# A change to a kernel

A Trainium2 kernel in Tile. Each change is traced through the code before it is run; then its result is given, and at the end why.

## The inputs

From the reference program:

~~~python
D_MODEL = 1024
BATCH = 1
SEQ = 512
DEPTH = 2
GRID_W = 64
CTX_LEN = 256
N_EVEN = (DEPTH + 1) // 2
N_ODD = DEPTH // 2
H_A = 4
DK_A = 128
DV_A = 128
H_B = 4
DK_B = 64
DV_B = 128
CONV_W = 3
CHUNK = 32
MIX_W = H_A * DV_A + H_B * DV_B
N_HEADS_C = 8
N_KV_C = 2
GROUP_C = N_HEADS_C // N_KV_C
HEAD_DIM = 128
AXIS_DIM = HEAD_DIM // 2
Q_BLOCK = 128
ROPE_THETA = 10000.0
D_QKV_C = (N_HEADS_C + 2 * N_KV_C) * HEAD_DIM
D_FF = ((8 * D_MODEL // 3 + 255) // 256) * 256
AB_SPLIT = (H_A * DK_A, H_A * DV_A, H_A * DV_A, H_A * DK_A, H_A * DK_A,
            2 * H_B * DK_B, H_B * DV_B, H_B * DV_B, 4 * H_B)
D_AB_IN = sum(AB_SPLIT)
kernel_name = "hybrid_hgrn2_mlstm_gqa_prefix_dit"
_drawn_inputs = setup_inputs
def setup_inputs(seed: int = 0) -> dict:
    key = jax.random.key(seed)
    ks = jax.random.split(key, 20)
    f32 = jnp.float32
    def nrm(k, shape, s):
        return jax.random.normal(k, shape, f32) * s
    ig_b = nrm(ks[11], (N_EVEN, 2, H_B), 0.01)
    fg_b = jnp.linspace(3.0, 6.0, H_B, dtype=f32) + nrm(ks[12], (N_EVEN, 2, H_B), 0.01)
    return {
        "x": nrm(ks[0], (BATCH, SEQ, D_MODEL), 1.0),
        "c": nrm(ks[1], (BATCH, D_MODEL), 1.0),
        "ctx": nrm(ks[2], (BATCH, CTX_LEN, D_MODEL), 1.0),
        "c_ctx": nrm(ks[3], (D_MODEL,), 1.0),
        "ada_w": nrm(ks[4], (DEPTH, D_MODEL, 6 * D_MODEL), 0.5 * D_MODEL ** -0.5),
        "ada_b": nrm(ks[5], (DEPTH, 6 * D_MODEL), 0.02),
        "norm_g": 1.0 + nrm(ks[6], (DEPTH, 4, D_MODEL), 0.02),
        "ffn_w_in": nrm(ks[7], (DEPTH, D_MODEL, 2 * D_FF), D_MODEL ** -0.5),
        "ffn_w_out": nrm(ks[8], (DEPTH, D_FF, D_MODEL), D_FF ** -0.5),
        "ab_w_in": nrm(ks[9], (N_EVEN, D_MODEL, D_AB_IN), D_MODEL ** -0.5),
        "ab_conv": nrm(ks[10], (N_EVEN, CONV_W, 2 * H_B * DK_B), CONV_W ** -0.5),
        "ab_gate_b": jnp.stack([ig_b, fg_b], axis=2).reshape(N_EVEN, 4, H_B),
        "hgrn_lb": nrm(ks[13], (2, DEPTH + 1, H_A * DK_A), 0.1),
        "ab_out_g": 1.0 + nrm(ks[14], (N_EVEN, MIX_W), 0.02),
        "ab_w_out": nrm(ks[15], (N_EVEN, MIX_W, D_MODEL), MIX_W ** -0.5),
        "attn_w_qkv": nrm(ks[16], (N_ODD, D_MODEL, D_QKV_C), D_MODEL ** -0.5),
        "attn_qk_g": 1.0 + nrm(ks[17], (N_ODD, 2, HEAD_DIM), 0.02),
        "attn_w_out": nrm(ks[18], (N_ODD, N_HEADS_C * HEAD_DIM, D_MODEL), (N_HEADS_C * HEAD_DIM) ** -0.5),
    }
def setup_inputs(seed=0):
    import zlib
    import numpy as np
    out = dict(_drawn_inputs(seed))
    spreads = {}
    factors = {'norm_g': 2.846, 'hgrn_lb': 5.124, 'ab_out_g': 8.0, 'attn_qk_g': 8.0}
    for name, (base, spread) in spreads.items():
        noise = np.random.default_rng([zlib.crc32(name.encode()), seed]).standard_normal(out[name].shape)
        drawn = base * np.exp(spread * noise) if base else spread * noise
        out[name] = __import__('jax').numpy.asarray(drawn.astype(out[name].dtype))
    for name, factor in factors.items():
        out[name] = (out[name] * factor).astype(out[name].dtype)
    return out
~~~

## The kernel

This version passes the check below. Parts that the changes do not touch are left out, as marked.

~~~python
from contextlib import ExitStack
import numpy as np
import concourse.bass as bass
import concourse.tile as tile
from concourse import mybir
from concourse._compat import with_exitstack
F32 = mybir.dt.float32
F32R = mybir.dt.float32r
BF16 = mybir.dt.bfloat16
I32 = mybir.dt.int32
AF = mybir.ActivationFunctionType
ALU = mybir.AluOpType
AX = mybir.AxisListType
PSUM = bass.MemoryType.PSUM
DRAM = bass.MemoryType.DRAM
P = 128
D = 1024
KD = D // P
CTX = 256
LAT = 512
T = CTX + LAT
NT = T // P
DFF = 2816
NF = DFF // P
EPS = 1e-6
WB = 6
RB = 3
EB = 3
NPJ = 10
NT3 = 9
GRID_W = 64
STEPS = (1, 1, 2, 3, 4)
L1D = 2
QB = 3
PRB = 3
# ... lines 36 to 55 stand in the diff
    c[:, C_RST:C_RST + T] = (np.arange(T) % 32 != 0)[None, :]
    pos = np.arange(LAT)
    inv = np.power(np.float32(10000.0), -np.arange(0, 64, 2, dtype=np.float32) / np.float32(64)).astype(np.float32)
    ang = np.stack([(pos // GRID_W).astype(np.float32)[:, None] * inv,
                    (pos % GRID_W).astype(np.float32)[:, None] * inv], axis=1)
    cos, sin = np.cos(ang), np.sin(ang)
    cosf = np.concatenate([cos, cos], axis=-1).reshape(LAT, P)
    sinf = np.concatenate([-sin, sin], axis=-1).reshape(LAT, P)
    rope = np.stack([cosf, sinf], axis=0).astype(np.float32)
    return c, rope
SB = 1
SA = (0, 0)
SC = 3
SD = 2
L1E = 3
PI = 3
FB = "3sTSTsTSTT" + "aasAASbsbBSBccCC" * 3 + "aaAAbbBBccCC"
A0 = (2, 2, 2)
A1 = (3, 3, 2)
A2 = (2, 1, 2)
ND = 2
VL, QF, OT = 3, 3, (0, 7, 9, 11)
YC = 704
HALVES = ((slice(0, 512),) * 2, (slice(512, 1024),) * 2)
class Net:
    def __init__(self, ctx, tc, ins, out, dbg=None):
        self.ctx, self.tc, self.nc = ctx, tc, tc.nc
        self.i, self.out = ins, out
        self.dbg_out = dbg or {}
        self.n = 0
    def nm(self, s):
        self.n += 1
        return f"{s}_{self.n}"
    def dbg(self, name, ap, sl=None):
        if name in self.dbg_out:
            dst = self.dbg_out[name]
            self.nc.sync.dma_start(dst if sl is None else dst[sl], ap)
    def pool(self, ctx, name, bufs=1, space=None):
        kw = {"reuse_waits": "tile"} if space is None else {"space": space}
        return ctx.enter_context(self.tc.tile_pool(name=name, bufs=bufs, **kw))
    def psa(self):
        return self.ps_a.tile([P, 1024], F32, tag="psa", name=self.nm("psa"))
    def psb(self):
        return self.ps_b.tile([P, 512], F32, tag="psb", name=self.nm("psb"))
    def psc(self):
        return self.ps_c.tile([P, 512], F32, tag="psc", name=self.nm("psc"))
    def wload(self, src, m, n):
        raw = self.wpool.tile([P, m, n], F32, tag="raw", name=self.nm("raw"), bufs=RB)
        self.nc.sync.dma_start(raw, src)
        return raw
    def wsplit(self, dst_pool, tag, src, m, n, scale=None, bufs=None, raw=None):
        nc = self.nc
        if raw is None:
            raw = self.wload(src, m, n)
# ... lines 110 to 120 left out
    def w_main(self, src, m, n, scale=None):
        return self.wsplit(self.wpool, "w", src, m, n, scale, bufs=WB)
    def w_ext(self, src, m, n, scale=None):
        return self.wsplit(self.xpool, "wx", src, m, n, scale, bufs=self.xbufs)
    def w_more(self, src, m, n, scale=None):
        return self.wsplit(self.ypool, "wy", src, m, n, scale, bufs=2)
# ... lines 127 to 129 left out
    def proj_t(self, ps, wh, wl, hh, hl, segs=SEG, nk=KD):
        mm = self.nc.tensor.matmul
        if len(segs) > 1 and max(n for _, _, n in segs) == 256:
            for sg in segs:
                self.proj_t(ps, wh, wl, hh, hl, (sg,), nk)
            return
        for k in range(nk):
            for st, movs in ((wh, (hh, hl)), (wl, (hh,))):
                for mi, mv in enumerate(movs):
                    first = k == 0 and st is wh and mi == 0
                    last = k == nk - 1 and st is wl
                    for o, t0, n in segs:
                        mm(ps[:, o:o + n], st[:, k, :], mv[:, k, t0:t0 + n], start=first, stop=last)
# ... lines 143 to 145 left out
    def proj_n(self, ws, hT, pair):
        mm = self.nc.tensor.matmul
        ps = self.psa()
        hh, hl = hT
        for t in range(2):
            o = ps[:, t * 512:t * 512 + 256]
            t0 = (2 * pair + t) * P
            for k in range(KD):
                wh, wl = ws[k // 4]
                for j, (a, b) in enumerate(((hh, wh), (hh, wl), (hl, wh))):
# ... lines 156 to 194 left out
    def constants(self):
        nc, work = self.nc, self.work
        self.cst = work.tile([P, C_W - P], F32, tag="cst", name="cst", bufs=1)
# ... lines 198 to 200 left out
        nc.sync.dma_start(self.cst, self.i["cst"][:, P:C_W])
        st = self.wpool.tile([P, 1024], F32, tag="raw", name="cst2", bufs=RB)
        nc.sync.dma_start(st[:, 0:C_ALL - C_W], self.i["cst"][:, C_W:])
        r = 0
        for ap, n in ((self.i["hgrn_lb"].rearrange("d j (h p) -> (d j h) p", p=P), 24),
                      (self.i["ab_conv"].rearrange("e w (b p) -> (e w b) p", p=P), 12),
                      (self.i["ab_out_g"].rearrange("e (k p) -> (e k) p", p=P), 8)):
            nc.sync.dma_start(st[r:r + n, 512:512 + P], ap)
            r += n
        ps = self.psb()
        nc.tensor.transpose(ps[:, :r], st[:r, 512:512 + P], self.ident[:r, :r])
        nc.vector.tensor_copy(self.par[:, 80:80 + r], ps[:, :r])
        nc.vector.tensor_copy(self.ident_r, self.ident)
        for d, c in enumerate((C_NF, C_NR)):
            nc.vector.tensor_copy(self.neg_r[d], st[:, c - C_W:c - C_W + P])
        nc.vector.tensor_copy(self.i2_r, st[:, C_I2 - C_W:C_I2 - C_W + 64])
        for n in range(4):
            r0 = C_I2 - C_W + 32 * (n // 2) + 2 * (n % 2)
            nc.vector.tensor_copy(self.selp[:, n, :].rearrange("p (h c) -> p h c", h=2),
                                  st[:, r0:r0 + 2].unsqueeze(2).broadcast_to([P, 2, 64]))
    def params(self):
        nc = self.nc
        ps = self.psb()
# ... lines 224 to 253 left out
    def ada(self, l, kind, acc=None):
# ... lines 255 to 296 left out
        pt = self.psb()
# ... lines 298 to 309 left out
    def gate_tile(self, pool, l, which, v):
        g = pool.tile([P, D], F32, tag="G", name=self.nm("G"), bufs=1)
        self.nc.gpsimd.dma_start(g, self.gates[(l, which)][v:v + 1, :].broadcast_to([P, D]))
        return g
    def new_h(self):
        h = self.hpool.tile([P, KD, T], F32R, tag="h", name=self.nm("hh"), bufs=2)
        l = self.hpool.tile([P, KD, T], F32R, tag="h", name=self.nm("hl"), bufs=2)
        return h, l
    def modulate_pair(self, l, kind, pair, xn, hT, c0=None, keep=None, k2s=range(KD // 2)):
# ... lines 319 to 321 left out
        hh, hl = hT
        for k2 in k2s:
            ps = self.psb()
# ... lines 325 to 329 left out
            ks = slice(2 * k2, 2 * k2 + 2)
# ... lines 331 to 336 left out
            if keep is None:
                ho, lo = hh[:, ks, c0:c0 + 256], hl[:, ks, c0:c0 + 256]
# ... lines 339 to 347 left out
    def begin(self, opool, pool, res):
# ... lines 349 to 351 left out
        self.hT = hh, hl = self.new_h()
        raw = opool.tile([P, NT, D], F32, tag="oall", name="xraw", bufs=1)
        self.prow = self.wpool.tile([P, 1024], F32, tag="raw", name="prow", bufs=RB)
        for r, name in enumerate(("c", "c_ctx")):
            nc.gpsimd.dma_start(self.prow[8 * r:8 * r + 8, 0:P], self.i[name].rearrange(
                "o (k p) -> (o k) p" if r == 0 else "(k p) -> k p", p=P))
        nc.scalar.dma_start(self.ident, self.i["cst"][:, C_ID:C_ID + P])
        nc.gpsimd.dma_start(self.prow[0:64, P:2 * P], self.i["norm_g"].rearrange("l i (k p) -> (l i k) p", p=P))
        nc.gpsimd.dma_start(self.prow[64:80, P:2 * P], self.i["ada_b"][0, 0:2 * D].rearrange("(k p) -> k p", p=P))
        for i in range(NT):
            nc.sync.dma_start(raw[:, i, :], self.x_rows(i))
        rooms = [lambda: self.t3("ada0", (P, 3, 256))] * 9 + [lambda: self.v4("ada0", (P, 3, 256))] * 4
        rooms += [lambda d=d: self.work.tile([P, 3, 256], F32, tag=f"at{d}", name=self.nm("ada0"), bufs=1) for d in range(2)]
# ... lines 365 to 381 left out
        for i in range(NT):
# ... lines 383 to 391 left out
        with ExitStack() as cx:
            self.behind(cx, [cv.ins])
            ps = self.psb()
# ... lines 395 to 401 left out
        xt = [pool.tile([P, T], F32, tag="pj", name=self.nm("xt"), bufs=self.npj) for _ in range(KD)]
# ... lines 403 to 410 left out
        def modulate(k):
            t = xt[k]
            for v, sl in ((1, slice(0, CTX)), (0, slice(CTX, T))):
                nc.vector.tensor_scalar(t[:, sl], t[:, sl], self.ab[:, 0, 0, v, k:k + 1], self.ab[:, 0, 1, v, k:k + 1],
                                        ALU.mult, ALU.add)
            ca = nc.scalar.copy(hh[:, k, :], t)
            cv = nc.vector.tensor_tensor(hl[:, k, :], t, hh[:, k, :].bitcast(F32), ALU.subtract)
            self.begun = [ca.ins, cv.ins]
        last = None
        for what in FB:
            with ExitStack() as cx:
                self.behind(cx, [last] if last else [])
                if what == "3":
                    pa = [self.psa()[:, ALL] for _ in range(2)]
                    pt = [self.psb()[:, :384] for _ in range(2)]
                    for i in range(NT):
# ... lines 427 to 432 left out
                    nc.vector.tensor_copy(xt[2][:, 384:T], pt[1])
                    wsplit(0, [])
                elif what == "T":
                    k = 3 + n["T"]
                    pt = [self.psb()[:, :384] for _ in range(2)]
                    for i in range(NT):
                        last = turn(pt[i // 3][:, i % 3 * P:i % 3 * P + P], k, i)
                    nc.scalar.copy(xt[k][:, 0:384], pt[0])
                    nc.vector.tensor_copy(xt[k][:, 384:T], pt[1])
# ... lines 442 to 451 left out
                elif what == "S":
# ... lines 453 to 456 left out
                    for q in range(2):
# ... lines 458 to 460 left out
                        else:
                            nc.vector.scalar_tensor_tensor(
                                self.ab[:, 0, 0, :, k], o[q], b0[:, KD + k:KD + k + 1],
                                self.par[:, 16 + k:17 + k].broadcast_to([P, 2]), ALU.add, ALU.mult)
# ... lines 465 to 470 left out
                else:
# ... lines 472 to 474 left out
                    if d not in z:
                        z[d] = [self.psb()[:, 0:w] for _, _, w in self.SEG] if d == 2 else self.psa()
                    wh, wl = early[d]
                    for j, (st, mv) in enumerate(((wh, hl),) if lo else ((wh, hh), (wl, hh))):
                        for q, (o, t0, w) in enumerate(self.SEG):
                            dst = z[d][q] if d == 2 else z[d][:, o:o + w]
                            last = mm(dst, st[:, k, :], mv[:, k, t0:t0 + w], start=k == 0 and j == 0 and not lo,
# ... lines 482 to 484 left out
        with ExitStack() as cx:
# ... lines 486 to 489 left out
            for q, (_, t0, w) in enumerate(self.SEG):
# ... lines 491 to 499 left out
    def pj(self, n, shape=(P, T), dt=F32):
        return self.work.tile(list(shape), dt, tag="pj", name=self.nm(n), bufs=self.npj)
    def t3(self, n, shape=(P, T), dt=F32):
# ... lines 503 to 520 left out
    def project_v(self, c0, g, dst):
        ws = self.natural_w(self.i["ab_w_in"][0], c0 + g * 256)
        for pair in range(3):
            ps = self.proj_n(ws, self.hT, pair)
            for hh in range(2):
                self.nc.scalar.copy(dst(pair, 2 * g + hh), ps[:, :, hh * P:(hh + 1) * P])
# ... lines 527 to 536 left out
    def norm_head(self, head):
        nc = self.nc
        o = self.oall[:, :, head * P:(head + 1) * P]
        sq = self.t3("sq", (P, NT, P))
        nc.scalar.activation(sq, o, AF.Square, scale=float(P) ** -0.5)
        ms = self.small.tile([P, NT], F32, tag="ms6", name=self.nm("ms6"), bufs=2)
        nc.vector.tensor_reduce(ms, sq, AX.X, ALU.add)
        r = self.rstd(ms, NT)
        nc.vector.tensor_tensor(o, o, r.unsqueeze(2).broadcast_to([P, NT, P]), ALU.mult)
    def hgrn_scan(self, h, pr):
        nc = self.nc
        q = pr["q"]
        rst = self.cst[:, C_RST - P:C_RST - P + T]
        t3 = self.t3
        keep = {}
        for d in range(2):
# ... lines 553 to 565 left out
            nc.vector.tensor_tensor(bm.rearrange("p (c t) -> p c t", t=32), bv,
                                    bv[:, :, mid:mid + 1].broadcast_to([P, 24, 32]), ALU.subtract)
            qe1 = t3("qe1")
            nc.scalar.activation(qe1, bm, AF.Exp)
            nc.vector.tensor_tensor(qe1, qe1, q, ALU.mult)
            ke1 = bm
            nc.scalar.activation(ke1, bm, AF.Exp, scale=-1.0)
            nc.vector.scalar_tensor_tensor(ke1, sn, oml, ke1, ALU.mult, ALU.mult)
            qe2 = t3("qe2")
            nc.scalar.activation(qe2, b, AF.Exp)
            dec = self.small.tile([P, 24], F32, tag="dec", name=self.nm("dec"), bufs=2)
            nc.vector.tensor_copy(dec, qe2.rearrange("p (c t) -> p c t", t=32)[:, :, last])
            nc.vector.tensor_tensor(qe2, qe2, q, ALU.mult)
            ke2 = t3("ke2")
            nc.vector.tensor_tensor(ke2.rearrange("p (c t) -> p c t", t=32),
                                    bv[:, :, last:last + 1].broadcast_to([P, 24, 32]), bv, ALU.subtract)
            nc.scalar.activation(ke2, ke2, AF.Exp)
            nc.vector.scalar_tensor_tensor(ke2, sn, oml, ke2, ALU.mult, ALU.mult)
            dv = dec.rearrange("p (i c) -> p i c", c=4)
            pre = self.small.tile([P, NT, 4], F32, tag="pre", name=self.nm("pre"), bufs=2)
            suf = self.small.tile([P, NT, 4], F32, tag="suf", name=self.nm("suf"), bufs=2)
            s64 = self.small.tile([P, NT, 4], F32, tag="s64", name=self.nm("s64"), bufs=2)
            dt = self.small.tile([P, NT], F32, tag="dt", name=self.nm("dt"), bufs=2)
            nc.gpsimd.memset(pre, 1.0)
            nc.gpsimd.memset(suf, 1.0)
            nc.gpsimd.memset(s64, 1.0)
            nc.vector.tensor_copy(s64[:, :, 0], dv[:, :, 1])
            nc.vector.tensor_copy(s64[:, :, 3], dv[:, :, 2])
            nc.vector.tensor_copy(pre[:, :, 1], dv[:, :, 0])
            nc.vector.tensor_copy(suf[:, :, 2], dv[:, :, 3])
            nc.vector.tensor_tensor(pre[:, :, 2], dv[:, :, 0], dv[:, :, 1], ALU.mult)
            nc.vector.tensor_tensor(suf[:, :, 1], dv[:, :, 3], dv[:, :, 2], ALU.mult)
            nc.vector.tensor_tensor(pre[:, :, 3], pre[:, :, 2], dv[:, :, 2], ALU.mult)
            nc.vector.tensor_tensor(suf[:, :, 0], suf[:, :, 1], dv[:, :, 1], ALU.mult)
            nc.vector.tensor_tensor(dt, pre[:, :, 3], dv[:, :, 3], ALU.mult)
            sq, sk = (pre, suf) if d == 0 else (suf, pre)
            def c32(ap):
                return ap.rearrange("p (c t) -> p c t", t=32)
            def bc(s):
                return s.rearrange("p i c -> p (i c)").unsqueeze(2).broadcast_to([P, 24, 32])
            q128 = t3("q128")
            nc.vector.tensor_tensor(c32(q128), c32(qe2), bc(sq), ALU.mult)
            k128 = b
            nc.vector.tensor_tensor(c32(k128), c32(ke2), bc(sk), ALU.mult)
            qh, kh = (2, 0) if d == 0 else (0, 2)
            qk64 = t3("qk64", (P, 2, NT, 64))
            q64, k64 = qk64[:, 0], qk64[:, 1]
            for dst, src, c in ((q64, qe2, qh), (k64, ke2, kh)):
                nc.vector.tensor_tensor(
                    dst.rearrange("p i (c t) -> p i c t", t=32),
                    src.rearrange("p (i c t) -> p i c t", c=4, t=32)[:, :, c:c + 2, :],
                    s64[:, :, c:c + 2].unsqueeze(3).broadcast_to([P, NT, 2, 32]), ALU.mult)
            yield
            kn = t3("kn")
            for g in range(2):
                pk = self.psb()
                for j in range(3):
                    i = 3 * g + j
                    nc.tensor.transpose(pk[:, j * P:(j + 1) * P], k128[:, i * P:(i + 1) * P], self.ident)
                nc.scalar.copy(kn[:, g * 384:(g + 1) * 384], pk[:, :384])
            order = [0, 1, 2, 3, 4, 5] if d == 0 else [1, 0, 5, 4, 3, 2]
            st = t3("st", (P, NT, P))
            va = self.va[h]
            for g in range(2):
                pu = self.psb()
                for n in range(3 * g, min(3 * g + 3, 5)):
                    i = order[n]
                    u = pu[:, (n - 3 * g) * P:(n - 3 * g + 1) * P]
                    nc.tensor.matmul(u, kn[:, i * P:(i + 1) * P], va[:, i, :], start=True, stop=True)
                for n in range(3 * g, min(3 * g + 3, 5)):
                    i = order[n]
                    u = pu[:, (n - 3 * g) * P:(n - 3 * g + 1) * P]
                    if n == 0:
                        nc.vector.tensor_copy(st[:, order[1], :], u)
                    else:
# ... lines 641 to 666 stand in the diff
        nc.vector.tensor_tensor(ats, self.at[0].rearrange("p i t -> p (i t)"),
                                self.at[1].rearrange("p i t -> p (i t)"), ALU.add)
        for g in range(2):
            po = self.psb()
            for j in range(3):
                i = 3 * g + j
                seq = [(ats[:, i * P:(i + 1) * P], self.va[h][:, i, :])]
                for d in range(2):
                    if i != (0, 1)[d]:
                        q128, st = keep[d]
                        seq.append((q128[:, i * P:(i + 1) * P], st[:, i, :]))
                for n, (a, v) in enumerate(seq):
                    nc.tensor.matmul(po[:, j * P:(j + 1) * P], a, v, start=n == 0, stop=n == len(seq) - 1)
            nc.scalar.copy(self.oall[:, 3 * g:3 * g + 3, h * P:(h + 1) * P],
                           po[:, :384].rearrange("p (j t) -> p j t", t=P))
    def mixer0(self, opool, pr):
        nc = self.nc
        self.oall = opool.tile([P, NT, D], F32, tag="oall", name="oall", bufs=1)
        self.at = []
        for d in range(2):
            t = self.work.tile([P, NT, P], F32, tag=f"at{d}", name=f"at{d}", bufs=1)
            with ExitStack() as cx:
                self.behind(cx, self.begun)
                nc.vector.memset(t, 0.0)
            self.at.append(t)
        bg = self.background((0, 2), (0, 3), (0, 4))
        self.va, self.vb = {}, {}
        def v_group(c0, g, store, width):
            for h in (2 * g, 2 * g + 1):
                store[h] = self.v4("v", (P, NT, width))
                if width > P:
                    nc.gpsimd.memset(store[h][:, :, P:width], 1.0)
            self.project_v(c0, g, lambda pair, h: store[h][:, 2 * pair:2 * pair + 2, 0:P])
        with ExitStack() as cx:
            self.behind(cx, self.begun)
            v_group(512, 0, self.va, P)
        for h in range(4):
            nx = {}
            dense = self.hgrn_proj(h + 1, nx) if h < 3 else iter(())
            for _ in self.hgrn_scan(h, pr):
                next(dense, None)
            for _ in dense:
                pass
            self.steps(bg, STEPS[0])
            pr = nx
            if h == 0:
                v_group(512, 1, self.va, P)
        self.mlstm_gates()
        self.qk = [None] * 4
        for p in range(2):
            for b in (p, 2 + p):
                self.qk[b] = self.mlstm_qk(b)
                self.steps(bg, STEPS[1])
            v_group(3072, p, self.vb, 129)
# ... lines 721 to 739 left out
    def steps(self, gen, n):
        for _ in range(n):
            if next(gen, self) is self:
                break
    def mlstm_gates(self):
# ... lines 745 to 753 left out
        for g, o in enumerate((0, 64, 32, 96)):
# ... lines 755 to 760 left out
        def row(n, parts=64):
            return self.t3(n, (parts, T))
# ... lines 763 to 772 left out
        f, r = slice(0, 32), slice(32, 64)
# ... lines 774 to 776 left out
        nc.vector.tensor_tensor_scan(m[r, CTX:T][:, ::-1], lf[r, CTX:T][:, ::-1], ig[r, CTX:T][:, ::-1],
# ... lines 778 to 781 left out
        for i in range(NT):
            s = slice(i * P, (i + 1) * P)
# ... lines 784 to 786 left out
        def sm(n):
            return self.small.tile([64, NT], F32, tag=n, name=self.nm(n), bufs=1)
# ... lines 789 to 803 left out
        self.gnat = self.small.tile([P, NT, 2, 2, 4], F32, tag="gnat", name="gnat", bufs=1)
        for g in range(2):
            pt = self.psb()
# ... lines 807 to 814 left out
        def stack(n, src, width=T):
            s = self.pj(n, (P, width), F32R)
            nc.scalar.copy(s[0:64, :], src)
            nc.vector.tensor_tensor(s[64:128, :], src, s[0:64, :].bitcast(F32), ALU.subtract)
# ... lines 819 to 821 left out
        mpb = mp.unsqueeze(2).broadcast_to([64, NT, P])
# ... lines 823 to 831 left out
        nc.vector.tensor_tensor(wk[:, 6:6 + T].rearrange("p (i t) -> p i t", t=P),
                                cf[0:64, :].rearrange("p (i t) -> p i t", t=P),
                                bm.unsqueeze(2).broadcast_to([64, NT, P]), ALU.add)
        nc.scalar.activation(wk, wk, AF.Exp)
        self.wkst = stack("wkst", wk, 262 + LAT)
    def mlstm_qk(self, blk):
        nc = self.nc
        ps = self.proj_chunk(2560 + blk * P)
        z = self.t3("z", (P, T + 4))
        for c in (0, 257, 258, 771):
            nc.vector.memset(z[:, c:c + 1], 0.0)
        nc.scalar.copy(z[:, 1:257], ps[:, 256:512])
        nc.scalar.copy(z[:, 259:771], ps[:, 512:1024])
        y = self.t3("y", (P, T + 4))
        def wc(w):
            return self.par[:, 104 + w * 4 + blk:105 + w * 4 + blk]
        n = T + 2
        nc.vector.tensor_scalar(y[:, 0:n], z[:, 0:n], wc(0), None, ALU.mult)
        nc.vector.scalar_tensor_tensor(y[:, 0:n], z[:, 1:n + 1], wc(1), y[:, 0:n], ALU.mult, ALU.add)
        nc.vector.scalar_tensor_tensor(y[:, 0:n], z[:, 2:n + 2], wc(2), y[:, 0:n], ALU.mult, ALU.add)
        nc.scalar.activation(z[:, 0:n], y[:, 0:n], AF.Sigmoid)
        out = []
        for hh in range(2 if blk < 2 else 1):
            dst = self.pj("qk")
            rows = slice(0, P)
            sc = 1.0
            if blk < 2:
                rows, sc = slice(64 * hh, 64 * hh + 64), 0.125
                nc.gpsimd.memset(dst[64 - 64 * hh:128 - 64 * hh, :], 0.0)
            nc.vector.scalar_tensor_tensor(dst[rows, 0:CTX], y[rows, 0:CTX], sc, z[rows, 0:CTX], ALU.mult, ALU.mult)
            nc.vector.scalar_tensor_tensor(dst[rows, CTX:T], y[rows, 258:n], sc, z[rows, 258:n], ALU.mult, ALU.mult)
            out.append(dst)
        return out if blk < 2 else out[0]
    def mlstm_pair(self, p):
        nc = self.nc
        q, k = self.qk[p], self.qk[2 + p]
        state = {}
        for d in range(2):
            sel = self.selp[:, 2 * d + p, :]
            qs = [self.t3("qs") for _ in range(2)]
            ks = self.t3("ks")
            dec = self.small.tile([P, NT], F32, tag="mdec", name=self.nm("mdec"), bufs=2)
            for g in range(2):
                pw = self.psb()
                cs = slice(g * 384, (g + 1) * 384)
                nc.tensor.matmul(pw[:, :384], sel, self.wist[:, cs], start=True, stop=True)
                for hh in range(2):
                    nc.vector.tensor_tensor(qs[hh][:, cs], q[hh][:, cs], pw[:, :384], ALU.mult)
            kn = self.t3("kn")
            for g in range(2):
                pk = self.psb()
                a, n = (0, 390) if g == 0 else (390, 384)
                nc.tensor.matmul(pk[:, :n], sel, self.wkst[:, a:a + n], start=True, stop=True)
                if g == 0:
                    nc.vector.tensor_copy(dec, pk[:, 0:6])
                cs = slice(g * 384, (g + 1) * 384)
                nc.vector.tensor_tensor(ks[:, cs], k[:, cs], pk[:, n - 384:n], ALU.mult)
                pt = self.psb()
                for j in range(3):
                    i = 3 * g + j
                    nc.tensor.transpose(pt[:, j * P:(j + 1) * P], ks[:, i * P:(i + 1) * P], self.ident)
# ... lines 893 to 915 stand in the diff
            for g in range(2):
                cs = slice(g * 384, (g + 1) * 384)
                pp = self.psb()
                for j in range(3):
                    i = 3 * g + j
                    s = slice(i * P, (i + 1) * P)
                    nc.tensor.matmul(pp[:, j * P:(j + 1) * P], k[:, s], q[hh][:, s], start=True, stop=True)
                for d in range(2):
                    r = 32 * d + h
                    sel = self.i2_r[:, r:r + 1].broadcast_to([P, P])
                    pe = self.psb()
                    nc.tensor.matmul(pe[:, :384], sel, self.rst[:, cs], start=True, stop=False)
                    nc.tensor.matmul(pe[:, :384].rearrange("p (j t) -> p j t", t=P), self.ident_r,
                                     self.neg_r[d].unsqueeze(1).broadcast_to([P, 3, P]), start=False, stop=True)
                    et = self.small.tile([P, 384], F32, tag="et", name=self.nm("et"), bufs=EB)
                    for j in range(3):
                        nc.scalar.activation(et[:, j * P:(j + 1) * P], pe[:, j * P:(j + 1) * P], AF.Exp,
                                             bias=self.gnat[:, 3 * g + j, 0, d, h:h + 1])
                    nc.vector.tensor_tensor(et, et, pp[:, :384], ALU.mult)
                    qs, st = state[d]
                    po = self.psb()
                    for j in range(3):
                        i = 3 * g + j
                        o = po[:, j * 129:(j + 1) * 129]
                        has = i != (0, 1)[d]
                        nc.tensor.matmul(o, et[:, j * P:(j + 1) * P], self.vb[h][:, i, :], start=True, stop=not has)
                        if has:
                            nc.tensor.matmul(o, qs[hh][:, i * P:(i + 1) * P], st[:, i, :], start=False, stop=True)
                    ov = po[:, :387].rearrange("p (j t) -> p j t", t=129)
                    dn = self.small.tile([P, 3], F32, tag="dn", name=self.nm("dn"), bufs=3)
                    nc.scalar.activation(dn, ov[:, :, 128], AF.Abs)
                    nc.vector.tensor_tensor(dn, dn, self.gnat[:, 3 * g:3 * g + 3, 1, d, h], ALU.max)
                    nc.vector.reciprocal(dn, dn)
                    dst = self.oall[:, 3 * g:3 * g + 3, 512 + h * P:512 + (h + 1) * P]
                    dnb = dn.unsqueeze(2).broadcast_to([P, 3, P])
                    if d == 0:
                        nc.vector.tensor_tensor(dst, ov[:, :, 0:128], dnb, ALU.mult)
                    else:
                        tmp = self.small.tile([P, 3, P], F32, tag="et", name=self.nm("otmp"), bufs=EB)
                        nc.vector.tensor_tensor(tmp, ov[:, :, 0:128], dnb, ALU.mult)
                        nc.vector.tensor_tensor(dst, dst, tmp, ALU.add)
    def residual(self, y, x1, res, G, pool, spill=None, yg=None, eng=None, junk="junk", late=False):
        nc = self.nc
        junk = pool.tile([P, D], BF16, tag=junk, name=self.nm("junk"), bufs=1)
        r = self.row_rstd(y, junk)
        yg = x1 if yg is None else yg
        cut = D if eng is None else eng
        nc.vector.tensor_tensor(yg[:, 0:cut], y[:, 0:cut], G[:, 0:cut], ALU.mult)
        if cut < D:
            nc.gpsimd.tensor_tensor(yg[:, cut:], y[:, cut:], G[:, cut:], ALU.mult)
        def end(before=None):
# ... lines 967 to 980 left out
    def deferred(self, n=1):
        for _ in range(n):
# ... lines 983 to 990 left out
    def mixer0_out(self, pool):
# ... lines 992 to 994 left out
        for k in range(KD):
            src = self.i["ab_w_out"][0, k * P:(k + 1) * P, :].unsqueeze(1)
            og = self.par[:, 116 + k:117 + k]
            w.append((self.w_main if k < 3 else self.w_ext)(src, 1, D, og))
        def transposed(i):
# ... lines 1000 to 1002 left out
            for h2 in range(2):
                pt = self.psb()
                for j in range(4):
                    k = 4 * h2 + j
                    nc.tensor.transpose(pt[:, j * P:(j + 1) * P], o[:, k * P:(k + 1) * P], self.ident)
                v = pt.rearrange("p (j t) -> p j t", t=P)
                nc.scalar.copy(oh[:, 4 * h2:4 * h2 + 4, :], v)
                nc.vector.tensor_tensor(ol[:, 4 * h2:4 * h2 + 4, :], v, oh[:, 4 * h2:4 * h2 + 4, :].bitcast(F32),
# ... lines 1011 to 1015 left out
        for i in range(NT):
            (oh, ol), nxt = nxt, transposed(i + 1) if i + 1 < NT else None
# ... lines 1018 to 1034 left out
    def out_mm(self, y, ops, halves=HALVES):
        mm = self.nc.tensor.matmul
        n = len(ops)
        for k, (ah, al, wh, wl) in enumerate(ops):
            for st, mvs in ((ah, (wh, wl)), (al, (wh,))):
                for mi, mv in enumerate(mvs):
                    first = k == 0 and st is ah and mi == 0
                    last = k == n - 1 and st is al
                    for s, o in halves:
                        mm(y[:, o], st, mv[:, s], start=first, stop=last)
    def last_tile(self, ops, ya, res, G, pool, dst):
        nc = self.nc
        yg = [self.small.tile([P, 512], F32, tag="et", name=self.nm("yg"), bufs=EB) for _ in range(2)]
        junk = pool.tile([P, D], BF16, tag="fsg", name=self.nm("junk"), bufs=1)
        ms = self.small.tile([P, 2], F32, tag="ms2", name="ms2", bufs=1)
        for hf in range(2):
            s = slice(hf * 512, (hf + 1) * 512)
            y = self.psb()
            self.out_mm(y, ops, ((s, slice(0, 512)),))
# ... lines 1054 to 1059 left out
        for hf in range(2):
            s = slice(hf * 512, (hf + 1) * 512)
            nc.vector.scalar_tensor_tensor(ya[:, s], yg[hf], r, res[:, s], ALU.mult, ALU.add)
            (nc.scalar if hf else nc.sync).dma_start(dst[:, s], ya[:, s])
    def ffn0_in(self, hT, pool, bg):
        nc = self.nc
        mm = nc.tensor.matmul
        hh, hl = hT
        win = self.i["ffn_w_in"][0]
        H = 3 * P
        self.gd = [self.dram.tile([P, 2, T], F32, name=f"gd{b}") for b in range(NF // 2)]
# ... lines 1071 to 1082 left out
        def room():
            return pool.tile([P, T], F32, tag="g", name=self.nm("g"), bufs=3)
# ... lines 1085 to 1093 left out
        for c in range(ND):
            pg = [self.psa() for _ in range(2)]
            for o, pr in ((256, (0, 1)), (512, (1, 2)), (768, (2, 3))) if c == 0 else ((256, (0, 1)), (512, (1, 3))):
                w = 256 * (pr[1] - pr[0])
                for n in range(2):
                    wh, wl = ahead[c, n]
                    dst = pg[n][:, o:o + w].rearrange("p (i s t) -> p i s t", s=2, t=P)
                    for k in range(KD):
                        for j, (a, b) in enumerate(((wh, hv[0]), (wh, hv[1]), (wl, hv[0]))):
# ... lines 1103 to 1116 left out
        for _ in prep:
            pass
        tt = T4
        b = {"11": (hh[:, 0:4, 0:H], hl[:, 0:4, 0:H]), "21": (hh[:, 4:8, 0:H], hl[:, 4:8, 0:H]),
             "22": (hh[:, 4:8, H:T], hl[:, 4:8, H:T])}
        def product(dst, w, x, first):
            (wh, wl), (xh, xl) = w, x
            for k in range(4):
                for j, (s, v) in enumerate(((wh, xh), (wh, xl), (wl, xh))):
# ... lines 1126 to 1129 left out
        for c in range(ND, NF):
# ... lines 1131 to 1133 left out
            pa, pb = self.psa(), self.psb()
            A, C, B = pa[:, 0:H], pa[:, 512:512 + H], pb[:, 0:H]
            q1 = pool.tile([P, H], F32, tag="q1", name=self.nm("q1"), bufs=2)
            e5, d = (self.small.tile([P, H], F32, tag="et", name=self.nm("ed"), bufs=EB) for _ in range(2))
# ... lines 1138 to 1152 left out
            nc.scalar.activation(sg[:, H:T], d, AF.Silu)
            product(A, w["s2"], tt[2], False)
            tt_op(u[:, H:T], A, e5, ALU.subtract)
# ... lines 1156 to 1162 left out
    def token_sums(self, room, pool):
        nc = self.nc
        m = self.oall.rearrange("p i d -> p (i d)").rearrange("p (i k s t) -> p i k s t", k=KD, s=2, t=P)
        out = [[pool.tile([P, 4, 3 * P], F32R, tag="tt", name=self.nm("tt"), bufs=8) for _ in range(2)] for _ in range(4)]
        for j in range(2):
            ks = slice(2 * j, 2 * j + 2)
            def block(k0, s):
                return m[:, :, k0 + 2 * j:k0 + 2 * j + 2, s, :]
# ... lines 1171 to 1178 left out
            x1, v1 = make(block(0, 0), block(0, 1), ALU.subtract)
            x2, v2 = make(block(4, 1), v1, ALU.add)
            keep(0, x1)
            x3, _ = make(block(0, 1), block(4, 1), ALU.subtract)
            keep(1, x2)
            x4, _ = make(block(4, 0), v2, ALU.subtract)
# ... lines 1185 to 1187 left out
    def ffn0_prep(self, c, pool, W):
# ... lines 1189 to 1191 left out
        def pair(mk, n):
            return [mk(n) for _ in range(2)]
# ... lines 1194 to 1224 left out
    def ffn0_out(self, pool, h1, bg):
# ... lines 1226 to 1232 left out
        def prep(n):
            half, b = blocks[n]
            if n == 0:
                gr = self.wpool.tile([P, 2, H], F32, tag="raw", name=self.nm("gr"), bufs=RB)
                gh, gl = (self.wpool.tile([P, 2, H], F32R, tag="w", name=self.nm("gh"), bufs=WB) for _ in range(2))
            else:
                gr = pool.tile([P, 2, H], F32, tag="gr", name=self.nm("gr"), bufs=2)
                gh, gl = (pool.tile([P, 2, H], F32R, tag="gt", name=self.nm("gh"), bufs=6) for _ in range(2))
# ... lines 1241 to 1243 left out
            w = [(self.w_ext if j and n else self.w_main)(wout[c * P:(c + 1) * P, :].unsqueeze(1), 1, D)
                 for j, c in enumerate((2 * b, 2 * b + 1))]
# ... lines 1246 to 1271 left out
        for n, (half, b) in enumerate(blocks):
            if b == 0:
                tiles = [self.psa(), self.psa()]
                ys = [[t[:, 0:512], t[:, 512:1024]] for t in tiles] + [[self.psb() for _ in range(2)]]
# ... lines 1276 to 1282 left out
            for ti in range(3):
                for j in range(2):
                    s = slice(ti * P, (ti + 1) * P)
                    (wh, wl), ah, al = w[j], gh[:, j, s], gl[:, j, s]
                    for st, mvs in ((ah, (wh, wl)), (al, (wh,))):
                        for mi, mv in enumerate(mvs):
                            for hf in range(2):
                                mm(ys[ti][hf], st, mv[:, 0, hf * 512:(hf + 1) * 512],
                                   start=b == 0 and j == 0 and st is ah and mi == 0, stop=b == NF // 2 - 1 and j == 1 and st is al)
# ... lines 1292 to 1295 left out
    def ffn(self, l, hT, tiles, pool, emit, yacc, bg=iter(())):
        nc = self.nc
        lat_only = len(tiles) == 4
        if lat_only:
            segs, sl, toff = ((0, 0, 512),), slice(0, 512), -2
# ... lines 1301 to 1316 left out
        def products(bi, gt, wo):
# ... lines 1318 to 1320 left out
            for ti, i in enumerate(tiles):
                s = slice((i + toff) * P, (i + toff + 1) * P)
# ... lines 1323 to 1352 left out
        early = {c: [ps for _, ps in x] for c, x in early.items()}
        for bi, blk in enumerate(blocks):
            gt = []
            wo = []
            for c in blk:
                if c in early:
                    pg = early.pop(c)
                else:
                    pg = []
                    for n, (w, ps) in enumerate(halves(c)):
# ... lines 1363 to 1373 left out
                wo.append(self.w_ext(wout[c * P:(c + 1) * P, :].unsqueeze(1), 1, D))
# ... lines 1375 to 1378 left out
    def rope_tables(self, pool, qpool):
# ... lines 1380 to 1390 left out
        for w in range(2):
# ... lines 1392 to 1394 left out
            nc.vector.tensor_tensor(cg, rp[:, 0], g[:, w, :].unsqueeze(1).broadcast_to([P, 4, P]), ALU.mult)
            nc.vector.tensor_tensor(sg, rp[:, 1], gs[:, w, :].unsqueeze(1).broadcast_to([P, 4, P]), ALU.mult)
# ... lines 1397 to 1400 left out
    def qk_norm(self, ps, pool, early):
# ... lines 1402 to 1410 left out
        if early:
            nc.vector.tensor_tensor(qn, qn, r.unsqueeze(2).broadcast_to([P, 4, P]), ALU.mult)
            return qn
        qn = pool.tile([P, 4, P], F32, tag="qn", name=self.nm("qn"), bufs=QB)
        for t in range(2):
            nc.vector.tensor_tensor(qn[:, 2 * t:2 * t + 2, :], ps[:, t, :].rearrange("p (h d) -> p h d", d=P),
                                    r[:, 2 * t:2 * t + 2].unsqueeze(2).broadcast_to([P, 2, P]), ALU.mult)
        return qn
    def rope(self, qn, w, ti):
# ... lines 1420 to 1422 left out
        src = qn.rearrange("p (t h) (a s c) -> p t h a s c", t=2, s=2, c=32)
        dst = rot.rearrange("p (t h) (a s c) -> p t h a s c", t=2, s=2, c=32)
        for t in range(2):
            st = sg[:, ti + t, :].rearrange("p (a s c) -> p a s c", s=2, c=32)
            for s in range(2):
                nc.vector.tensor_tensor(dst[:, t, :, :, s, :], src[:, t, :, :, 1 - s, :],
                                        st[:, :, s, :].unsqueeze(1).broadcast_to([P, 2, 2, 32]), ALU.mult)
        q4 = qn.rearrange("p (t h) d -> p t h d", t=2)
        nc.vector.tensor_tensor(q4, q4, cg[:, ti:ti + 2, :].unsqueeze(2).broadcast_to([P, 2, 2, P]), ALU.mult)
        nc.vector.tensor_tensor(qn, qn, rot, ALU.add)
    def to_t(self, src, dh, dl, h0, c0):
        nc = self.nc
        pt = self.psb()
        for t in range(2):
            for h in range(2):
                nc.tensor.transpose(pt[:, h * 256 + t * P:h * 256 + (t + 1) * P], src[:, 2 * t + h, :], self.ident)
# ... lines 1439 to 1442 left out
    def mixer1(self, hT, qpool):
# ... lines 1444 to 1447 left out
        with ExitStack() as cx:
            kp = self.pool(cx, "kvp")
            kh = kp.tile([P, 2, T], F32R, tag="kh", name="kh", bufs=1)
            kl = kp.tile([P, 2, T], F32R, tag="kl", name="kl", bufs=1)
            vh = kp.tile([P, NT, 256], F32R, tag="vh", name="vh", bufs=1)
            vl = kp.tile([P, NT, 256], F32R, tag="vl", name="vl", bufs=1)
            tp = self.pool(cx, "l1q")
            ws = {}
            def unit(kind, c0, pair):
# ... lines 1457 to 1467 left out
                if pair == 0:
                    nc.vector.tensor_tensor(qn, qn, self.qkg[:, 1, :].unsqueeze(1).broadcast_to([P, 4, P]), ALU.mult)
# ... lines 1470 to 1475 left out
            with ExitStack() as cy:
# ... lines 1477 to 1481 left out
                nc.sync.dma_start(self.qkg, self.i["attn_qk_g"].rearrange("e w p -> e (w p)").broadcast_to(
# ... lines 1483 to 1497 left out
    def attend(self, qh, ql, kh, kl, vh, vl, other):
        nc = self.nc
        mm = nc.tensor.matmul
        with ExitStack() as cx:
            tp = self.pool(cx, "l1a")
            def scores(h, qt):
                kv = h // 4
                qs = slice(qt * P, (qt + 1) * P)
                s = self.psa()
                for st, mvs in ((qh, (kh, kl)), (ql, (kh,))):
                    for mi, mv in enumerate(mvs):
                        for o, t0, n in self.SEG:
                            mm(s[:, o:o + n], st[:, h, qs], mv[:, kv, t0:t0 + n],
                               start=st is qh and mi == 0, stop=st is ql)
                mx = self.small.tile([P, 1], F32, tag="mx", name=self.nm("mx"), bufs=3)
                nc.vector.tensor_reduce(mx, s[:, ALL], AX.X, ALU.max, negate=True)
                pr = tp.tile([P, T], F32, tag="pr", name=self.nm("pr"), bufs=PRB)
# ... lines 1515 to 1519 left out
            def turned(pr, pth, ptl, q2):
                for half in range(2):
                    tpz = self.psb()
# ... lines 1523 to 1530 left out
            def mix(h, qp, pth, ptl):
                kv = h // 4
                po = self.psc()
                vs = slice(kv * P, (kv + 1) * P)
                for st_ in range(NT):
                    for n, (a, b) in enumerate(((vh, pth), (vh, ptl), (vl, pth))):
                        mm(po[:, :256], a[:, st_, vs], b[:, st_, :], start=st_ == 0 and n == 0,
                           stop=st_ == NT - 1 and n == 2)
                cs = slice(qp * 256, (qp + 1) * 256)
# ... lines 1540 to 1542 left out
            for h in range(8):
                for qp in range(2):
                    pth = tp.tile([P, NT, 256], F32R, tag="pt", name=self.nm("pth"), bufs=4)
                    ptl = tp.tile([P, NT, 256], F32R, tag="pt", name=self.nm("ptl"), bufs=4)
# ... lines 1547 to 1561 left out
    def mixer1_out(self, oT, pool, hT):
        nc = self.nc
        oh, ol = oT
        hh, hl = hT
        G = self.gate_tile(pool, 1, 1, 0)
        w = []
        for k in range(KD):
            src = self.i["attn_w_out"][0, k * P:(k + 1) * P, :].unsqueeze(1)
            w.append((self.w_main if k < 3 else self.w_more if k == 3 else self.w_ext)(src, 1, D))
        xn = {}
        for i in range(2, NT):
            s = slice((i - 2) * P, (i - 1) * P)
# ... lines 1574 to 1582 left out
            if i % 2 == 1:
                self.after(A2[i // 2], lambda i=i: self.modulate_pair(1, 2, i // 2, [xn[i - 1], xn[i]], (hh, hl),
                                                             c0=(i // 2 - 1) * 256))
        self.deferred(2)
    def run(self):
# ... lines 1588 to 1591 left out
        self.x1 = [self.dram.tile([P, D], F32, name=f"x1_{i}") for i in range(NT)]
        self.x2 = [self.dram.tile([P, D], F32, name=f"x2_{i}") for i in range(NT)]
        with ExitStack() as m0:
# ... lines 1595 to 1614 left out
            for i in range(NT):
# ... lines 1616 to 1630 left out
        with ExitStack() as m6:
# ... lines 1632 to 1634 left out
            hh = self.hpool.tile([P, KD, LAT], F32R, tag="h", name="h1h", bufs=2)
            hl = self.hpool.tile([P, KD, LAT], F32R, tag="h", name="h1l", bufs=2)
            with ExitStack() as m8:
                op = self.pool(m8, "out1")
                self.xpool, self.xbufs = op, 8
                self.mixer1_out(oT, op, (hh, hl))
        with ExitStack() as m7:
# ... lines 1642 to 1646 left out
            self.ffn(1, (hh, hl), range(2, NT), op, emit1, yacc)
# ... lines 1648 to 1653 left out
def kernel(**inputs):
# ... lines 1655 to 1658 left out
    cst, rope = shape_constants()
    given = {name: np.ascontiguousarray(inputs[name]) for name in _INS}
    given["cst"] = cst
# ... lines 1662 to 1670 left out
~~~

## The check

Each version is built for the chip and then run in the instruction-level simulator with its race detector on. The run must end, and the outputs must be finite and agree with the reference within bounds. A version can fail by a data race, a semaphore race, a deadlock, NaN or inf, wrong values, a read of memory that it has not written, or a refusal by the build. The simulator fills memory that was never written with NaN and refuses most reads of bytes that still belong to an earlier tile. Tile gives a tile its slot at its first write; tiles of one tag take their slots in the order in which the code first writes them, while other ready work may be reordered; a deadlock over slots is found when the kernel is built. The race detector takes semaphore waits and drains, with what follows from them, as order. Queue order serves between TensorE's matmuls and transposes, except in the row-tile case below; on another engine it does not order a compute instruction's write after an earlier compute instruction's read, whatever the distance. It also counts as data races, when nothing orders them, two engines on one PSUM bank and 32-partition quadrant, reads included; two matmuls from different row tiles of one tiling mode into one bank and quadrant; and two Pool instructions in which different Q7 cores both read or both write the same 16 partitions, the cores being counted from each operand's start partition. A wait on an engine's compute instruction covers its earlier compute instructions. Most reads of SBUF or PSUM bytes last written under another tensor's name are refused, padding included.

## Change 1, to the kernel above

~~~diff
--- before.py
+++ after.py
@@ -36,20 +36,17 @@
 TD = 3
 MD = 4
 ALL = slice(256, 1024)
-C_ID, C_MF, C_MR, C_DF, C_DR, C_RST = 0, 128, 256, 384, 512, 640
-C_W = 640 + T
+C_ID, C_MF, C_MR, C_RST = 0, 128, 256, 384
+C_W = 384 + T
 C_NF, C_NR, C_I2 = C_W, C_W + 128, C_W + 256
 C_ALL = C_I2 + 64
 def shape_constants():
     s = np.arange(P)[:, None]
     t = np.arange(P)[None, :]
-    same = (s // 32) == (t // 32)
     c = np.zeros((P, C_ALL), np.float32)
     c[:, C_ID:C_ID + P] = s == t
     c[:, C_MF:C_MF + P] = s <= t
     c[:, C_MR:C_MR + P] = s >= t
-    c[:, C_DF:C_DF + P] = same & (s <= t)
-    c[:, C_DR:C_DR + P] = same & (s >= t)
     c[:, C_NF:C_NF + P] = np.where(s <= t, 0.0, -1e30)
     c[:, C_NR:C_NR + P] = np.where(s >= t, 0.0, -1e30)
     c[:, C_I2:C_I2 + 64] = (s % 64) == np.arange(64)[None, :]
@@ -641,26 +638,25 @@
                         nc.vector.scalar_tensor_tensor(st[:, order[n + 1], :], st[:, i, :], dt[:, i:i + 1], u,
                                                        ALU.mult, ALU.add)
             at = self.at[d]
-            full, diag = ((C_MF, C_DF) if d == 0 else (C_MR, C_DR))
-            srow, tcol = (0, 64) if d == 0 else (64, 0)
+            pw = [self.psb() for _ in range(2)]
+            rows = (0, 1) if d == 0 else (2, 3)
+            def block(i, s, t, n, k, q):
+                c = i % 3 * P
+                nc.tensor.matmul(pw[i // 3][32 * s:32 * s + 32, c + 32 * t:c + 32 * t + n], k, q, start=True, stop=True)
+            def chunk(x, i, c):
+                return x[:, i * P + 32 * c:i * P + 32 * c + 32]
+            for i in range(NT):
+                for s in range(4):
+                    block(i, s, s, 32, chunk(ke1, i, s), chunk(qe1, i, s))
+                for n, s in enumerate(rows):
+                    block(i, s, 2 - rows[0], 64, k64[:, i, 32 * n:32 * n + 32], q64[:, i, :])
+                    s, t = 2 * n + d, 2 * n + 1 - d
+                    block(i, s, t, 32, chunk(ke2, i, s), chunk(qe2, i, t))
+            mask = C_MF if d == 0 else C_MR
+            mk = self.cst[:, mask - P:mask].bitcast(I32).unsqueeze(1).broadcast_to([P, 3, P])
             for g in range(2):
-                px, py = self.psb(), self.psb()
-                for j in range(3):
-                    i = 3 * g + j
-                    nc.tensor.matmul(px[:, j * P:(j + 1) * P], ke2[:, i * P:(i + 1) * P],
-                                     qe2[:, i * P:(i + 1) * P], start=True, stop=True)
-                for j in range(3):
-                    i = 3 * g + j
-                    nc.tensor.matmul(px[srow:srow + 64, j * P + tcol:j * P + tcol + 64], k64[:, i, :],
-                                     q64[:, i, :], start=True, stop=True)
-                for j in range(3):
-                    i = 3 * g + j
-                    nc.tensor.matmul(py[:, j * P:(j + 1) * P], ke1[:, i * P:(i + 1) * P],
-                                     qe1[:, i * P:(i + 1) * P], start=True, stop=True)
-                for m, src in ((full, px), (diag, py)):
-                    mk = self.cst[:, m - P:m].bitcast(I32).unsqueeze(1).broadcast_to([P, 3, P])
-                    nc.vector.copy_predicated(at[:, 3 * g:3 * g + 3, :], mk,
-                                              src[:, :384].rearrange("p (j t) -> p j t", t=P))
+                nc.vector.copy_predicated(at[:, 3 * g:3 * g + 3, :], mk,
+                                          pw[g][:, :384].rearrange("p (j t) -> p j t", t=P))
             keep[d] = (q128, st)
         yield
         ats = t3("ats")
@@ -893,23 +889,19 @@
                 nc.scalar.copy(kn[:, cs], pt[:, :384])
             order = [0, 1, 2, 3, 4, 5] if d == 0 else [1, 0, 5, 4, 3, 2]
             st = self.t3("mst", (P, NT, 129))
-            for g in range(2):
-                pu = self.psb()
-                ns = range(3 * g, min(3 * g + 3, 5))
-                for n in ns:
-                    i = order[n]
-                    for hh in range(2):
-                        nc.tensor.matmul(pu[64 * hh:64 * hh + 64, (n - 3 * g) * 129:(n - 3 * g + 1) * 129],
-                                         kn[:, i * P + 64 * hh:i * P + 64 * hh + 64],
-                                         self.vb[2 * p + hh][:, i, :], start=True, stop=True)
-                for n in ns:
-                    i, nx = order[n], order[n + 1]
-                    u = pu[:, (n - 3 * g) * 129:(n - 3 * g + 1) * 129]
-                    if n == 0:
-                        nc.vector.tensor_copy(st[:, nx, :], u)
-                    else:
-                        nc.vector.scalar_tensor_tensor(st[:, nx, :], st[:, i, :], dec[:, i:i + 1], u,
-                                                       ALU.mult, ALU.add)
+            pu = [self.psb() for _ in range(2)]
+            def part(n):
+                return pu[n // 3][:, n % 3 * 129:n % 3 * 129 + 129]
+            for n in range(5):
+                i = order[n]
+                for hh in range(2):
+                    nc.tensor.matmul(part(n)[64 * hh:64 * hh + 64, :], kn[:, i * P + 64 * hh:i * P + 64 * hh + 64],
+                                     self.vb[2 * p + hh][:, i, :], start=True, stop=True)
+            nc.vector.tensor_copy(st[:, order[1], :], part(0))
+            for n in range(1, 5):
+                i = order[n]
+                nc.vector.scalar_tensor_tensor(st[:, order[n + 1], :], st[:, i, :], dec[:, i:i + 1], part(n),
+                                               ALU.mult, ALU.add)
             state[d] = (qs, st)
         for hh in range(2):
             h = 2 * p + hh
~~~

### Trace

1. The hunks, in order.
- Hunk 1: drops `C_DF`, `C_DR` and `same`. `C_RST` goes 640 to 384, `C_W` 1408 to 1152. `cst` shrinks by 256 columns.
- Hunk 2 (`hgrn_scan`): `px`, `py` per g become `pw`, two `psb` tiles of one bank each. They are filled by 32-partition block matmuls, then read by one `copy_predicated` per g under `C_MF` or `C_MR`.
- Hunk 3 (`mlstm_pair`): both `pu` tiles (tag `psb`) are declared first, all 10 matmuls are issued, then the state chain follows.

2. Constants. `self.cst` is `[P, C_W - P]` = 1024 columns, loaded from `cst[:, 128:1152]`. `rst` is `cst[:, 256:1024]`, 768 columns, which fits exactly. `C_NF`, `C_NR`, `C_I2` are used as offsets from `C_W`, so those offsets stay 0, 128, 256. `C_ALL - C_W` stays 320. The masks are `cst[:, 0:128]` for d=0 and `cst[:, 128:256]` for d=1, holding `s <= t` and `s >= t`. No printed line still names `C_DF` or `C_DR`. The declaration of the `cst` DRAM tensor is left out.

3. Blocks written for d=0, with `rows = (0, 1)`. A block (s,t) means partitions 32s.., columns c+32t...
- The diagonal loop writes (0,0), (1,1), (2,2), (3,3).
- n=0: `block(i, 0, 2, 64, ...)` writes (0,2), (0,3). Then `s, t = 0, 1` writes (0,1).
- n=1: `block(i, 1, 2, 64, ...)` writes (1,2), (1,3). Then `s, t = 2, 3` writes (2,3).
That is 10 blocks, the whole upper triangle. Never written: (1,0), (2,0), (2,1), (3,0), (3,1), (3,2). The reassignment of `s` inside the loop is harmless, because `enumerate` rebinds it on each trip.

4. Blocks written for d=1, with `rows = (2, 3)` and `2 - rows[0] = 0`.
- The diagonal is written as before.
- n=0 writes (2,0), (2,1), then `s, t = 1, 0` gives (1,0).
- n=1 writes (3,0), (3,1), then `s, t = 3, 2` gives (3,2).
This is the whole lower triangle. The six upper blocks are never written.

5. Do the written blocks hold the old values?
- Old diagonal: `py` = `ke1`ᵀ`qe1`, copied last under `same & (s <= t)` for d=0 and `same & (s >= t)` for d=1. The new diagonal blocks use `ke1`, `qe1` and the triangular mask, which inside a diagonal block is the same mask.
- Old 64×64 corner: `srow, tcol = (0, 64)` for d=0 and `(64, 0)` for d=1, from `k64[:, i, :]`. The new code splits it into `k64[:, i, 0:32]` and `k64[:, i, 32:64]` on the same partitions and columns.
- Old (0,1), (2,3) and (1,0), (3,2) came from `ke2`ᵀ`qe2`, and so do the new ones.
Wherever the mask is set, the values agree.

6. Placement and flags. i=0 gives `pw[0]`, c=0. i=2 gives `pw[0]`, c=256, and the last column is 256+64+64=384. i=3 gives `pw[1]`, c=0. i=5 gives `pw[1]`, c=256. Every matmul has `start=True, stop=True`. The Trainium skill, PSUM — Partial Sum Buffer, states that such a matmul clears the written-bits over its bank and quadrants but leaves the data, so earlier blocks survive and nothing accumulates. The same fact means that nothing zeroes or fills the blocks that are skipped.

7. Legality of the small matmuls. The stationary operand is `[128, 32]`, the moving operand `[128, 32]` or `[128, 64]`, both starting at SBUF partition 0. The output starts at PSUM partition 0, 32, 64 or 96. The Trainium skill, TensorE: Matmul & The Clock Gate, allows column tile positions at 0/32/64/96 taken from the output's start partition, and reports a measured 4×4 packing. It also carries a warning in its XBUS note that quadrant 3 is "not supported", which leaves some doubt on s=3, `pw[..][96:128]`. A refusal is possible but is not shown by the printed lines. All matmuls contract over the full 128 rows, so no two come from different row tiles and queue order serves between them.

8. What does `copy_predicated` read? The source is `pw[g][:, :384].rearrange("p (j t) -> p j t", t=P)`: all 128 partitions, 384 columns. In the old code every one of those bytes was written by a full 128×128 matmul into `px` or `py`. Now, for h=0, d=0, g=0, partitions 32..63 × columns 0..31 of `pw[0]` (block (1,0), i=0) lie inside the source pattern. No instruction writes them under the name of `pw[0]`: no memset and no matmul covers them. Six of 16 blocks per token tile, 18 per `pw` tile, are in this state.

9. Whose bytes are they? The `psb` slots were used before by `pk` (`pk[:, :384]`, three full transposes), by `pu`, and by the earlier phases, so the bytes were last written under another tile's name. The check refuses such a read, padding included. Does the mask close it? The mask is 0 at every skipped block (s > t for d=0), so the stale values do not reach `at`, and `at` stays at its `memset(t, 0.0)` there. That protects the values only. The predicate selects which elements are stored, while the source access pattern still names the whole region. The read is therefore of bytes belonging to an earlier tile, on the first call of `hgrn_scan`, on every schedule.

10. Slots and order in hunk 2. Two `psb` tiles are live, as `px` and `py` were. `pw[0]` is first written at i=0 and `pw[1]` at i=3. Both are released by VectorE copies that depend only on these matmuls, `cst` and `at`. With two slots no cycle forms; the pool's `bufs` is left out. The removed block carried only Tile-generated waits, which follow the new tiles. The VectorE read of `pw[0]` can overlap matmuls into `pw[1]`, which is a different bank.

11. Hunk 3. `part(n)` gives n=0: `pu[0][:, 0:129]`, n=2: `pu[0][:, 258:387]`, n=3: `pu[1][:, 0:129]`, n=4: `pu[1][:, 129:258]`. These are the old offsets. hh=0 and hh=1 write partitions 0..63 and 64..127, so every part read is fully written. The chain writes `st[:, order[1]]` from `part(0)`, then `order[n+1]` from `order[n]` for n=1..4, the same as before. At most two `psb` tiles are needed and the readers wait on the matmuls. This hunk is sound, and it runs after `hgrn_scan` in any case.

12. Weighing. The constants, the block arithmetic and hunk 3 close. A build refusal over the output at partition 96 would come first, but it is only possible. The source read of `copy_predicated` over `pw[0][:, :384]`, which covers 18 blocks that this tile never wrote, is certain on every schedule at h=0, d=0. A pass needs the simulator to ignore masked-out source elements, which the stated rule does not suggest. The forecast is a refused read of PSUM that still holds another tile's data.

Verdict before the run: it reads memory that it has not written, or goes out of bounds (chance of passing: 22 in 100).

### Result

The version read memory that it had not written, or went out of bounds.

~~~text
RuntimeError: Attempt to read data for psum tensor psb_144_981 (id: 38) accessed memory that's potentially conflicting with
  - psb_140_963 (line 96, id: 35)
~~~

## Trying a fix

Steps 8 and 9 found this fault. `psb_144_981` is the tile being read, likely `pw[0]`. `psb_140_963`, id 35, holds the conflicting bytes. Counting `nm` calls backwards, it is likely the second `pk`. The repair keeps `copy_predicated` inside the written blocks. Hunk 3 fills every part it reads.

~~~diff
--- before.py
+++ after.py
@@ -654,8 +654,11 @@
                     block(i, s, t, 32, chunk(ke2, i, s), chunk(qe2, i, t))
             mask = C_MF if d == 0 else C_MR
-            mk = self.cst[:, mask - P:mask].bitcast(I32).unsqueeze(1).broadcast_to([P, 3, P])
             for g in range(2):
-                nc.vector.copy_predicated(at[:, 3 * g:3 * g + 3, :], mk,
-                                          pw[g][:, :384].rearrange("p (j t) -> p j t", t=P))
+                for s in range(4):
+                    rs = slice(32 * s, 32 * s + 32)
+                    lo, hi = (32 * s, P) if d == 0 else (0, 32 * s + 32)
+                    mk = self.cst[rs, mask - P + lo:mask - P + hi].bitcast(I32).unsqueeze(1).broadcast_to([32, 3, hi - lo])
+                    nc.vector.copy_predicated(at[rs, 3 * g:3 * g + 3, lo:hi], mk,
+                                              pw[g][rs, :384].rearrange("p (j t) -> p j t", t=P)[:, :, lo:hi])
             keep[d] = (q128, st)
         yield
~~~

For d=0, row block s reads columns 32s to 127; for d=1 it reads 0 to 32s+31. These are exactly the blocks the matmuls write, and the skipped part of `at` keeps its zeros. Mask, source and output start in the same quadrant. The new risks are eight smaller copies per direction instead of two, and a build refusal of the output at partition 96 that the first fault hid. Both look small, so a pass is likely. Chance of passing: 90 in 100.

The patched version passed the check.

The run confirms that reading only written blocks passes the simulator; the patched version was not run on a chip. The patch removes the refused read and gives up one wide copy per `g` for four. By the code it stores the same elements of `at` as the failing version, since the mask was 0 on the skipped blocks, so it only quiets the check. The forecast's "that the first fault hid" is false: the failing version was already built when the read was refused. Naming the second `pk` rests on the left-out `t3`.

## Why change 1 failed

For most reads, and for `copy_predicated`'s here, every element that the source pattern names must have been written under that tile's own name; the check's rule on reads states it for most reads. A mask narrows what `copy_predicated` stores, not what it reads. Before the change, full 128×128 matmuls into `px` and `py` wrote every byte read.

By the code the mask is 0 on all six blocks, so stale data would likely not reach `at`, and only the checker objects; not run on a chip.

The trace in hindsight. Steps 8 and 9 decided it, and they hold: the source pattern is wider than the blocks written, and the mask guards the values alone.

The runs settle step 7's doubt for the build: outputs starting at PSUM partition 96 were accepted, in the failing and the patched version; on a chip this is not run. The refusal is also what step 12 expected of masked-out source elements. Step 10's slot reasoning rested on the left-out `bufs` of the `psb` pool, and no deadlock appeared. The patched version keeps hunks 1 and 3, and its pass agrees with steps 2 and 11, though neither hunk was tested alone.

To carry over. When full matmuls into a PSUM tile are replaced by partial blocks, list the blocks written and compare them with the whole source pattern of each reader. A predicate mask limits what `copy_predicated` stores, but the simulator checks every byte that the source pattern names.
